# A change to a kernel

A Trainium2 kernel in Tile. Each change is traced through the code before it is run; then its result is given, and at the end why.

## The inputs

From the reference program:

~~~python
D_MODEL = 1024
BATCH = 1
SEQ = 256
DEPTH = 1
RET_HEADS = 4
RET_DK = 256
RET_DV = 512
RET_CHUNK = 128
RET_QK_W = RET_HEADS * RET_DK
RET_V_W = RET_HEADS * RET_DV
ATT_GROUPS = ((128, 1), (512, 4), (2048, 16))
N_ATT_GROUPS = len(ATT_GROUPS)
ATT_HEADS_PER_GROUP = 4
ATT_HEAD_DIM = 128
ATT_GROUP_W = ATT_HEADS_PER_GROUP * ATT_HEAD_DIM
N_ATT_HEADS = N_ATT_GROUPS * ATT_HEADS_PER_GROUP
REL_BUCKETS = 32
REL_MAX_DIST = 2048
D_FF = 4 * D_MODEL
N_BRANCHES = 2
RMS_EPS = 1e-6
GN_EPS = 1e-5
ROPE_BASE = 10000.0
IN_SIZES = ([RET_QK_W, RET_QK_W, RET_V_W, RET_V_W]
            + [ATT_GROUP_W] * (3 * N_ATT_GROUPS)
            + [D_MODEL] * N_BRANCHES)
IN_COLS = sum(IN_SIZES)
IN_OFFSETS = [sum(IN_SIZES[:i + 1]) for i in range(len(IN_SIZES) - 1)]
DEPTH_2 = 2
MLA_HEADS = 8
MLA_NOPE = 64
MLA_ROPE = 32
MLA_V = 64
MLA_Q_RANK = 256
MLA_KV_RANK = 128
Q_BLOCK = 128
POS_MAX_OFFSET = 4096
MLSTM_HEADS = 4
MLSTM_DH = 64
MLSTM_CHUNK = 64
M_INIT = -1e30
TOP_K = 2
def setup_inputs(seed=0):
    out = dict(first_inputs(seed))
    for name, value in second_inputs(seed + 1).items():
        if name != "x":
            out[name + "_2"] = value
    return out
def setup_inputs(seed=0):
    import zlib
    import numpy as np
    out = dict(_drawn_inputs(seed))
    spreads = {}
    factors = {'norm1_g': 3.435,
     'ret_gn_g': 5.767,
     'ret_gn_b': 5.675,
     'norm2_g': 2.747,
     'mla_q_norm_2': 8.0,
     'mla_kv_norm_2': 8.0,
     'mlstm_norm_2': 8.0,
     'ssd_conv_b_2': 8.0,
     'ssd_d_2': 8.0,
     'ssd_norm_2': 6.902,
     'router_group_b_2': 8.0,
     'router_expert_b_2': 7.161}
    for name, (base, spread) in spreads.items():
        noise = np.random.default_rng([zlib.crc32(name.encode()), seed]).standard_normal(out[name].shape)
        drawn = base * np.exp(spread * noise) if base else spread * noise
        out[name] = __import__('jax').numpy.asarray(drawn.astype(out[name].dtype))
    for name, factor in factors.items():
        out[name] = (out[name] * factor).astype(out[name].dtype)
    return out
~~~

## The kernel

This version passes the check below. Parts that the changes do not touch are left out, as marked.

~~~python
import itertools
import math
from contextlib import ExitStack, nullcontext
import numpy as np
import concourse.bass as bass
import concourse.tile as tile
from concourse import mybir
F32 = mybir.dt.float32
F32R = mybir.dt.float32r
I32 = mybir.dt.int32
AF = mybir.ActivationFunctionType
OP = mybir.AluOpType
AX = mybir.AxisListType
PSUM = bass.MemoryType.PSUM
DRAM = bass.MemoryType.DRAM
D = 1024
T = 256
KB = D // 128
# ... lines 19 to 23 left out
def host_constants():
# ... lines 25 to 48 left out
    sq = [
        (s == c), np.ones((128, 128)), (s <= c), (s >= c), (s < c), (s == 127 - c),
# ... lines 51 to 66 left out
class Kern:
    BANKS = {"mm": "X", "acc": "X", "A": "A", "y": "A", "B": "B", "gu": "B"}
    def __init__(self, tc, ctx, I, out):
        self.tc, self.nc, self.I, self.out = tc, tc.nc, I, out
        self.ctx = ctx
        self.cp = ctx.enter_context(tc.tile_pool(name="cp", bufs=1))
        self.ring = ctx.enter_context(tc.tile_pool(name="ring", bufs=3))
        self.xp = ctx.enter_context(tc.tile_pool(name="xp", bufs=2))
# ... lines 75 to 79 left out
    def psum(self, on=True):
        if self.pst is not None:
# ... lines 82 to 87 left out
    def ps(self, *shape, tag="sm"):
        tag = next(self.turns) if tag == "sm" else self.BANKS[tag]
        return self.pp.tile(list(shape), F32, name=self.nm("ps"), tag=tag, bufs=4 if tag == "X" else 2)
    def nm(self, s):
        self.n += 1
        return f"{s}_{self.n}"
    def small(self, *shape, tag="s", bufs=None, dt=F32):
        bufs = bufs or (16 if tag in ("s1", "s2", "s4") else 8)
        return self.sm.tile(list(shape), dt, name=self.nm(tag), tag=tag, bufs=bufs)
# ... lines 97 to 103 left out
    def wsplit(self, raw, pool=None, wtag="w", bufs=None):
# ... lines 105 to 111 left out
        with ExitStack() as c:
            for i in self.gate or ():
                c.enter_context(self.tc.issue_after(i.ins))
            self.nc.scalar.activation(hv, raw, AF.Copy)
            self.nc.vector.tensor_sub(lv, raw, hv)
        return hv, lv
    def wchunks(self, w, k0, k1, cols, free=None, **own):
        n = sum(c[1] for c in cols)
        step = CH // n
        for kb in range(k0, k1, step):
            m = min(step, k1 - kb)
# ... lines 123 to 126 left out
            self.gate = self.mark if free is not None and (kb - k0) // step >= free else None
# ... lines 128 to 136 left out
    def proj_nat(self, xT, w, cols, k0=0, k1=KB, tag="mm", apart=False, free=None):
        n = sum(c[1] for c in cols)
        acc = [self.ps(128, 512, tag=tag) for _ in range(2)]
        def run(kb, h, l, t):
            ts = slice(t * 128, t * 128 + 128)
            self.mm3(acc[t][:, :n], (xT[0][:, kb, ts], xT[1][:, kb, ts]), (h, l), kb == k0, kb == k1 - 1)
        chunks = self.wchunks(w, k0, k1, cols, free)
# ... lines 144 to 153 left out
    def proj_tr(self, xT, w, cols, k0=0, k1=KB, xk0=None, tag="mm", **own):
        n = sum(c[1] for c in cols)
        xk0 = k0 if xk0 is None else xk0
        nb = n // 128
        acc = [self.ps(128, 2, 256, tag=tag) for _ in range((nb + 1) // 2)]
        for kb, h, l in self.wchunks(w, k0, k1, cols, **own):
            kx = xk0 + kb - k0
            for b in range(nb):
                bs = slice(b * 128, b * 128 + 128)
                self.mm3(acc[b // 2][:, b % 2, :], (h[:, bs], l[:, bs]), (xT[0][:, kx, :], xT[1][:, kx, :]),
                         kb == k0 and b % 2 == 0, kb == k1 - 1 and (b % 2 == 1 or b == nb - 1))
        return acc
    def proj_wide(self, xT, w, kbs, acc, xk0=0, first=True, last=True, hold=0, after=None):
        held = []
# ... lines 168 to 170 left out
        for i, kb in enumerate(kbs):
            h, l = self.wsplit(self.wraw([(w[kb * 128 : kb * 128 + 128, 0:D].unsqueeze(1), 0)], 1, D))
# ... lines 173 to 184 left out
    def held_wide(self, xT, w, kbs, acc):
        held = [self.wsplit(self.wraw([(w[kb * 128 : kb * 128 + 128, 0:D].unsqueeze(1), 0)], 1, D)) for kb in kbs]
# ... lines 187 to 199 left out
    def split_to(self, hi, lo, src):
        return self.nc.scalar.activation(hi, src, AF.Copy), self.nc.vector.tensor_sub(lo, src, hi)
    def transposed(self, x, t, xT, tag="sm"):
        ts = slice(t * 128, t * 128 + 128)
        for b in range(0, KB, 4):
            p = self.ps(128, 4, 128, tag=tag)
            for j in range(4):
                self.nc.tensor.transpose(p[:, j], x[:, t, (b + j) * 128 : (b + j) * 128 + 128], self.ident)
# ... lines 208 to 210 left out
    def new_T(self, name):
        return [self.xp.tile([128, KB, 256], F32R, name=self.nm(name), tag="xt", bufs=2) for _ in range(2)]
    def new_x(self, name):
        return self.xp.tile([128, 2, D], F32, name=self.nm(name), tag="xn", bufs=2)
    def row(self, pool, ap, n, tag):
        t = pool.tile([128, n], F32, name=self.nm(tag), tag=tag, bufs=1)
        self.nc.scalar.dma_start(t, bass.AP(tensor=ap.tensor, offset=ap.offset, ap=[[0, 128], [1, n]]))
        return t
    def setup(self):
        nc, I = self.nc, self.I
# ... lines 221 to 223 left out
        self.ident, self.ones, self.tri, self.triB, self.stri, self.flip = (v(i) for i in range(6))
        self.mbF, self.mbB = v(6, 2), v(7, 2)
        self.p1 = self.cp.tile([128, 80], F32, name="p1")
# ... lines 227 to 232 left out
        nc.gpsimd.memset(self.mean[:, 0:1], -1.0 / D)
        nc.gpsimd.memset(self.mean[:, 1:2], -1.0 / (32 * D))
# ... lines 235 to 241 left out
    def load_cols(self, dst, src, n, tag="sm"):
        nc = self.nc
        r = self.ring.tile([128, CH], F32, name=self.nm("raw"), tag="raw", bufs=RAW_BUFS)[:, :128]
        nc.sync.dma_start(r[:n], src)
        p = self.ps(128, 512)
        nc.tensor.transpose(p[:, :n], r[:n], self.ident[:n, :n])
        nc.vector.tensor_copy(dst, p[:, :n])
    def first(self, done):
        nc, I, tc = self.nc, self.I, self.tc
        V, S, G, PE, SY = nc.vector, nc.scalar, nc.gpsimd, nc.tensor, nc.sync
# ... lines 252 to 259 left out
        p1 = self.p1
        sc = self.cp.tile([128, 8], F32, name="silu_c")
        th = self.small(128, 8, tag="s8")
        S.activation(th, c_t, AF.Tanh, scale=0.5)
        V.tensor_scalar(th, th, 1.0, 0.5, op0=OP.add, op1=OP.mult)
        V.tensor_mul(sc, th, c_t)
        rp = ExitStack()
        pa = rp.enter_context(tc.tile_pool(name="pa", bufs=1))
# ... lines 268 to 271 left out
        def ada_acc(cols, n, own, pe=None):
            wv = w_ada.rearrange("(p k) n -> p k n", k=8)
            acc = phase.tile([128, 512], F32, name=self.nm("ada"), tag="ada", bufs=2)[:, :n]
            step = CH // n
            for k0 in range(0, 8, step):
                parts, o = [], 0
                for src, width in cols:
                    parts.append((wv[:, k0 : k0 + step, src : src + width], o))
                    o += width
                raw = self.wraw(parts, step, n, pool=phase, tag="araw", bufs=ADA_BUFS if phase is pr else 2)
                if pe:
                    pe(raw, k0)
                for k in range(step):
                    if pe and k0 + k >= 8 - ADA_PE:
                        continue
                    if k0 + k == 0:
                        V.tensor_scalar(acc, raw[:, k, :], sc[:, 0:1], None, op0=OP.mult)
                    else:
                        V.scalar_tensor_tensor(acc, raw[:, k, :], sc[:, k0 + k : k0 + k + 1], acc, op0=OP.mult, op1=OP.add)
            return acc
        mod = self.cp.tile([128, 32], F32, name="mod")
        def ada_cols(which, kb, n, own):
            base = which * 3 * D
            p = self.ps(128, 512)
            def rest(raw, k0):
                for k in range(max(k0, 8 - ADA_PE), k0 + raw.shape[1]):
                    for j in range(2 * n):
                        PE.matmul(p[:, j : j + 1], raw[:, k - k0, j * 128 : j * 128 + 128], sc[:, k : k + 1], start=k == 8 - ADA_PE and j == 0, stop=False)
            acc = ada_acc([(base + kb * 128, n * 128), (base + D + kb * 128, n * 128)], 2 * n * 128, own, None if own else rest)
            for j in range(2 * n):
                PE.matmul(p[:, j : j + 1], acc[:, j * 128 : j * 128 + 128], self.ones[:, 0:1], start=(own or ADA_PE == 0) and j == 0, stop=j == 2 * n - 1)
            o = which * 16 + kb
            V.tensor_add(mod[:, o : o + n], p[:, 0:n], p1[:, o : o + n])
            for j in range(n):
                V.tensor_scalar(mod[:, o + 8 + j : o + 9 + j], p[:, n + j : n + j + 1], p1[:, o + 8 + j : o + 9 + j],
                                p1[:, 32 + which * 8 + kb + j : 33 + which * 8 + kb + j], op0=OP.add, op1=OP.mult)
        gd = self.dp.tile([2, D], F32, name="gate_rows")
        def ada_row(which, j):
            base = (2 + 3 * which) * D + j * 512
# ... lines 311 to 314 left out
            PE.matmul(p[:1], self.ones[:, 0:1], acc, start=True, stop=True)
# ... lines 316 to 320 left out
        def stats(x, t, junk, ssq, rstd):
# ... lines 322 to 325 left out
            self.rsqrt(rstd[:, t : t + 1], ssq[:, t : t + 1], 1.0 / D, 1e-6)
        hT = self.new_T("h1T")
# ... lines 328 to 330 left out
        for t in range(2):
            stats(x, t, xn, ssq, rstd)
            S.activation(xn[:, t], x[:, t], AF.Copy, scale=rstd[:, t : t + 1])
            for b in range(0, KB, 4):
                p = self.ps(128, 4, 128)
                for j in range(4):
                    PE.transpose(p[:, j], xn[:, t, (b + j) * 128 : (b + j) * 128 + 128], self.ident)
                if b:
                    V.tensor_copy(xT[:, b : b + 4, t * 128 : t * 128 + 128], p)
                else:
                    S.activation(xT[:, b : b + 4, t * 128 : t * 128 + 128], p, AF.Copy)
        self.load_cols(p1, I["p1"], 80)
        V.tensor_scalar(p1[:, 8:16], p1[:, 8:16], 1.0, None, op0=OP.add)
        V.tensor_scalar(p1[:, 24:32], p1[:, 24:32], 1.0, None, op0=OP.add)
        V.tensor_scalar(p1[:, 48:80], p1[:, 48:80], 0.5, None, op0=OP.mult)
        a_q = [self.ps(128, 2, 256, tag="mm") for _ in range(2)]
        a_k = [self.ps(128, 2, 256, tag="mm") for _ in range(2)]
        a_v = [self.ps(128, 512) for _ in range(2)]
        ada_cols(0, 0, 1, False)
        for kb in range(KB):
# ... lines 351 to 354 left out
            self.split_to(hT[0][:, kb, :], hT[1][:, kb, :], tmp)
# ... lines 356 to 358 left out
            xr = (hT[0][:, kb, :], hT[1][:, kb, :])
# ... lines 360 to 363 left out
            for t in range(2):
                ts = slice(t * 128, t * 128 + 128)
                self.mm3(a_v[t], (hT[0][:, kb, ts], hT[1][:, kb, ts]), (hv[:, 0], lv[:, 0]), kb == 0, kb == KB - 1)
# ... lines 367 to 381 left out
        def vcopy(acc, pool, tag):
            v = pool.tile([128, 2, 512], F32, name=self.nm(tag), tag=tag)
            S.activation(v[:, 0], acc[0], AF.Copy)
            S.activation(v[:, 1], acc[1], AF.Copy)
            return v
        def ret_out(rT, k0):
            for c in range(2):
                acc = self.proj_tr(rT, I["w_ret_out"], [(c * 512, 512)], k0, k0 + 8, xk0=0)
                for j in range(2):
                    dst = retT[:, c * 4 + 2 * j : c * 4 + 2 * j + 2]
                    if k0 == 0:
                        S.activation(dst, acc[j], AF.Copy)
# ... lines 394 to 396 left out
        for h in range(RET_H):
            if h == 2:
                a_q = self.proj_tr(hT, w_in, [(512, 512)])
                a_k = self.proj_tr(hT, w_in, [(1024 + 512, 512)])
# ... lines 401 to 405 left out
            if h:
                a_v = self.proj_nat(hT, w_in, [(2048 + h * 512, 512)])
# ... lines 408 to 417 left out
            a_g = self.proj_tr(hT, w_in, [(4096 + h * 512, 512)])
# ... lines 419 to 425 left out
            if h % 2 == 0:
                rT = [pr.tile([128, KB, 256], F32R, name=self.nm("rT"), tag="rT") for _ in range(2)]
            o = [self.ps(128, 512) for _ in range(2)]
# ... lines 429 to 442 left out
            for j in range(2):
                p = self.ps(128, 2, 256)
                for b in range(2):
                    blk = 2 * j + b
                    for t in range(2):
                        PE.transpose(p[:, b, t * 128 : t * 128 + 128], y[:, t, blk * 128 : blk * 128 + 128], self.ident)
                for b in range(2):
                    ch = h * 4 + 2 * j + b
                    S.activation(r[:, 2 * j + b], p[:, b], AF.Identity, bias=p1[:, 64 + ch : 65 + ch], scale=p1[:, 48 + ch : 49 + ch])
# ... lines 452 to 478 left out
        for g in range(ATT_G):
# ... lines 480 to 483 left out
            a = self.proj_tr(hT, w_in, [(base, 512)])
            qT = pt.tile([128, 4, 256], F32, name=self.nm("qT"), tag="qT")
            for j in range(2):
                S.activation(qT[:, 2 * j : 2 * j + 2].rearrange("p b (t i) -> p (b t) i", i=128), backwards(a[j].rearrange("p b (t i) -> p (b t) i", i=128)),
                             AF.Copy, scale=ATT_D ** -0.5)
            a = self.proj_tr(hT, w_in, [(base + 512, 512)])
            kT = pt.tile([128, 4, 256], F32, name=self.nm("kT"), tag="kT")
            for j in range(2):
                S.activation(kT[:, 2 * j : 2 * j + 2], a[j], AF.Copy)
            v = vcopy(self.proj_nat(hT, w_in, [(base + 1024, 512)]), pt, "av")
# ... lines 494 to 497 left out
            for h in range(4):
# ... lines 499 to 508 left out
                for j in range(3):
                    PE.transpose(p[:, j * 128 : j * 128 + 128], s[:, j * 128 : j * 128 + 128], self.ident)
                e = pt.tile([128, 384], F32, name=self.nm("e"), tag="e", bufs=1)
                S.activation(e, p[:, :384], AF.Copy)
# ... lines 513 to 521 left out
            for _ in range(2 if g else 1):
# ... lines 523 to 527 left out
        for gate in range(2):
            for c in range(2):
                a = self.proj_tr(hT, w_in, [(6144 + 4608 + gate * D + c * 512, 512)])
# ... lines 531 to 541 left out
        W = [self.small(128, 4, 2, tag="s8") for _ in range(3)]
# ... lines 543 to 554 left out
        for g in range(3):
            V.tensor_mul(W[g], W[g], tot)
            for t in range(2):
                for h in range(4):
                    hs = slice(h * 128, h * 128 + 128)
                    if g == 0:
                        S.activation(att[:, t, hs], o_all[0][:, t, hs], AF.Copy, scale=W[g][:, h, t : t + 1])
# ... lines 562 to 571 left out
        for c in range(2):
            a = self.proj_tr(attT, I["w_att_out"], [(c * 512, 512)], 0, 4)
            for j in range(2):
# ... lines 575 to 577 left out
                S.activation(retT[:, bs], retT[:, bs], AF.Copy, scale=0.5)
# ... lines 579 to 582 left out
        pm = pm_.enter_context(tc.tile_pool(name="pm", bufs=2))
        g1 = self.row(pm, gd[0:1], D, "g1")
        g2 = self.row(pm, gd[1:2], D, "g2")
        gf = self.row(pm, I["norm_f_g"], D, "gf")
        x1 = self.new_x("x1")
        h2T = self.new_T("h2T")
        junk = pm.tile([128, 2, D], F32, name="junk", bufs=1)
        acc = [[self.ps(128, 512, tag="mm") for _ in range(2)] for _ in range(2)]
        def residual(dst, src, acc, gate, t, ms):
            for c in range(2):
# ... lines 593 to 596 left out
                S.activation(junk[:, t, cs], dst[:, t, cs], AF.Square, scale=D ** -0.5, accum_out=ms[:, c : c + 1])
        def rms(rstd, ms):
            t = self.small(128, 1, tag="s1")
            G.tensor_scalar(t, ms[:, 0:1], ms[:, 1:2], 1e-6, op0=OP.add, op1=OP.add)
            G.tensor_tensor(rstd, t, self.mhalf[:, 0:1], op=OP.pow)
        def second_norm(t):
            ms, rstd = self.small(128, 2, tag="s2"), self.small(128, 1, tag="s1")
            residual(x1, x, acc, g1, t, ms)
            rms(rstd, ms)
            ts = slice(t * 128, t * 128 + 128)
            for b in range(0, KB, 4):
                cs = slice(b * 128, b * 128 + 512)
                S.activation(junk[:, t, cs], x1[:, t, cs], AF.Copy, scale=rstd)
                p = self.ps(128, 4, 128)
                tmp = pm.tile([128, 4, 128], F32, name=self.nm("ht"), tag="ht")
                for j in range(4):
                    kb = b + j
                    PE.transpose(p[:, j], junk[:, t, kb * 128 : kb * 128 + 128], self.ident)
# ... lines 615 to 623 left out
        acc = [[self.ps(128, 512) for _ in range(2)] for _ in range(2)]
        nf = D_FF // 512
        def ff1(f):
            a = self.proj_tr(h2T, I["w_ff1"], [(f * 512, 512)], **(dict(pool=pm, wtag="f", bufs=4) if f == 0 else {}))
            hh = [pm.tile([128, 4, 256], F32R, name=self.nm("ffh"), tag=f"ffh{i}") for i in range(2)]
            for j in range(2):
# ... lines 630 to 632 left out
                self.split_to(hh[0][:, 2 * j : 2 * j + 2], hh[1][:, 2 * j : 2 * j + 2], r)
            return hh
        x2 = self.new_x("x2")
        def final(t):
            ms, rstd = self.small(128, 2, tag="s2"), self.small(128, 1, tag="s1")
# ... lines 638 to 643 left out
        def ff2(f, hh):
            self.proj_wide(hh, I["w_ff2"], list(range(f * 4, f * 4 + 4)), acc, xk0=f * 4, first=f == 0, last=f == nf - 1,
# ... lines 646 to 654 left out
    def second_setup(self):
        nc, I = self.nc, self.I
        V, S, G, SY = nc.vector, nc.scalar, nc.gpsimd, nc.sync
# ... lines 658 to 676 left out
        V.tensor_scalar(kk, kk, big, None, op0=OP.subtract)
# ... lines 678 to 696 left out
        for l in range(2):
# ... lines 698 to 701 left out
            for kb in range(KB):
                self.nc.tensor.matmul(p, self.ones, self.gw[:, l, kb], start=kb == 0, stop=kb == KB - 1)
# ... lines 704 to 706 left out
        V.tensor_add(self.sel, self.ident[:48, 0:16], self.ident[:48, 32:48])
        self.count = pc.tile([128, 1], F32, name="count")
        V.memset(self.count, 0.0)
    def residual2(self, r, t, c, x, acc, sums, nm, _):
        V = self.nc.vector
# ... lines 712 to 716 left out
    def squares(self, r, t, c, acc, _, nm, ssq):
        self.nc.scalar.activation(acc, r[:, t, c * 512 : c * 512 + 512], AF.Square, scale=1.0 / 32, bias=nm[:, 1:2], accum_out=ssq[:, c : c + 1])
    def deviation(self, ssq):
        G = self.nc.gpsimd
        rs, u = self.small(128, 1, tag="s1"), self.small(128, 1, tag="s1")
# ... lines 722 to 724 left out
    def sums(self):
        return tuple(self.small(128, 2, tag="s2") for _ in range(3))
    def normalize(self, r, t, x, acc, rows):
        V = self.nc.vector
# ... lines 729 to 734 left out
        nm, rs = sums[1], self.deviation(sums[2])
# ... lines 736 to 740 left out
    def layer(self, l, x, xT, rounds, track, done):
        nc, I, tc = self.nc, self.I, self.tc
        V, S, G, PE, SY = nc.vector, nc.scalar, nc.gpsimd, nc.tensor, nc.sync
# ... lines 744 to 746 left out
        pa = st_.enter_context(tc.tile_pool(name=f"mix{self.nm('')}", bufs=2))
# ... lines 748 to 760 left out
        for t in range(2):
            V.tensor_scalar(cn[:, t, 0:256], a[t][:, 0:256], rst[:, t, 0:1], None, op0=OP.mult)
            V.tensor_scalar(cn[:, t, 256:384], a[t][:, 256:384], rst[:, t, 1:2], None, op0=OP.mult)
            S.activation(qn[:, t, 8, 64:96], a[t][:, 384:416], AF.Copy)
# ... lines 765 to 778 left out
        for b in range(3):
            p = self.ps(128, 2, 256, tag="A")
            for t in range(2):
                PE.transpose(p[:, 0, t * 128 : t * 128 + 128], cn[:, t, b * 128 : b * 128 + 128], self.ident)
            tmp = pa.tile([128, 256], F32, name=self.nm("g"), tag="th")
            S.activation(tmp, p[:, 0], AF.Copy, scale=p2[:, b : b + 1])
# ... lines 785 to 789 left out
        S.activation(e, e, AF.Exp, scale=-1.0)
        V.tensor_scalar(z, e, 2.0, None, op0=OP.add)
# ... lines 792 to 797 left out
        V.scalar_tensor_tensor(e, e, 1.0, z, op0=OP.add, op1=OP.mult)
        V.tensor_scalar(e, e, 2.0, None, op0=OP.mult)
        sp = pa.tile([128, 2, 16], F32, name=self.nm("sp"), tag="sp", bufs=1)
        V.scalar_tensor_tensor(sp, v16, 0.0, e, op0=OP.max, op1=OP.add)
# ... lines 802 to 808 left out
        p = self.ps(128, 2, 16, tag="B")
# ... lines 810 to 812 left out
        PE.matmul(p[:, 0, b_], self.ones, R[:, 1, b_], start=False, stop=False)
        PE.matmul(p[:, 1, f], self.ones, R[:, 0, f], start=False, stop=False)
# ... lines 815 to 826 left out
        p = self.ps(128, 2, 256, tag="B")
        for t in range(2):
            PE.transpose(p[:48, 0, t * 128 : t * 128 + 128], UC[:, t], self.ident)
# ... lines 830 to 835 left out
        S.activation(us, ur, AF.Copy)
        V.tensor_sub(us[32:48], ur[32:48], us[32:48])
        p = self.ps(128, 4, 16, tag="B")
        for d in range(2):
            for t in range(2):
                PE.transpose(p[:, d * 2 + t, :], ur[:16, 1 + d, t * 128 : t * 128 + 128], self.ident[:16, :16])
# ... lines 842 to 847 left out
        def conv(j, acc):
# ... lines 849 to 851 left out
            S.activation(xp_[:, :, 2:258], acc, AF.Copy)
# ... lines 853 to 857 left out
            th = pa.tile([128, 2, 256], F32, name=self.nm("th"), tag="th")
            S.activation(th, zc[:, 2 * j : 2 * j + 2], AF.Tanh)
            V.scalar_tensor_tensor(zc[:, 2 * j : 2 * j + 2], th, 1.0, zc[:, 2 * j : 2 * j + 2], op0=OP.add, op1=OP.mult)
# ... lines 861 to 864 left out
        for t in range(2):
            ts = slice(t * 128, t * 128 + 128)
            for c in range(2):
# ... lines 868 to 871 left out
                S.activation(qn[:, t, c * 4 : c * 4 + 4], p[:, :384].rearrange("p (h c) -> p h c", c=96), AF.Copy)
# ... lines 873 to 875 left out
            tt = [self.small(128, 9, 16, tag="rp", bufs=4) for _ in range(4)]
# ... lines 877 to 888 left out
        for t in range(2):
            PE.transpose(p[:96, 0, t * 128 : t * 128 + 128], qn[:, t, 8], self.ident)
        V.tensor_copy(kr[64:96], p[64:96, 0])
        v = pa.tile([128, 2, 512], F32, name=self.nm("v"), tag="v", bufs=1)
        for t in range(2):
# ... lines 894 to 896 left out
            S.activation(v[:, t], p, AF.Copy)
        qTs, kTs = [], []
        for hp in range(4):
# ... lines 900 to 904 left out
            S.activation(kT[:64], p[:64], AF.Copy)
# ... lines 906 to 908 left out
        def attend(hp):
            p = self.ps(128, 2, 256, tag="A")
            for j in range(2):
                for t in range(2):
                    PE.transpose(p[:96, j, t * 128 : t * 128 + 128], qn[:, t, hp * 2 + j], self.ident)
            qT = pa.tile([96, 2, 256], F32, name=self.nm("qT"), tag="qT")
            S.activation(qT, p[:96], AF.Copy)
            kT = kTs[hp]
            PTs = []
            for j in range(2):
# ... lines 919 to 923 left out
                V.tensor_reduce(mx, p, axis=AX.X, op=OP.max)
                V.tensor_scalar(mx, mx, -(96.0 ** -0.5), None, op0=OP.mult)
                P = pa.tile([128, 2, 256], F32, name=self.nm("P"), tag="cv")
                for t in range(2):
                    S.activation(P[:, t], p[:, t], AF.Exp, bias=mx[:, t : t + 1], scale=96.0 ** -0.5, accum_out=den[:, t, h : h + 1])
                p = self.ps(128, 2, 256, tag="A")
                for s in range(2):
                    for t in range(2):
                        PE.transpose(p[:, s, t * 128 : t * 128 + 128], P[:, t, s * 128 : s * 128 + 128], self.ident)
                PT = pa.tile([128, 2, 256], F32, name=self.nm("PT"), tag="PT")
                S.activation(PT, p, AF.Copy)
                PTs.append(PT)
# ... lines 936 to 948 left out
            q = self.ps(128, 256, tag="B")
# ... lines 950 to 969 left out
        def space(h):
            g = h // 2
            if h == 0:
                p = self.ps(128, 2, 256, tag="B")
                for t in range(2):
                    for b in range(2):
                        PE.transpose(p[:, t, b * 128 : b * 128 + 128], zc[:, b, t * 128 : t * 128 + 128], self.ident)
                S.activation(xs, p, AF.Copy)
                for k in range(2):
                    p = self.ps(128, 2, 256, tag="B")
# ... lines 980 to 982 left out
                    S.activation(cbs[k], p, AF.Copy)
# ... lines 984 to 992 left out
            p = self.ps(128, 2, 64, tag="B")
# ... lines 994 to 997 left out
        def space_end(g):
# ... lines 999 to 1005 left out
            for t in range(2):
                S.activation(H[:, t, 768 + g * 128 : 896 + g * 128], yy[:, t, gc], AF.Copy, scale=rst[:, t : t + 1])
        a_qk = [self.ps(128, 2, 256, tag="mm") for _ in range(2)]
        a_vo = [self.ps(128, 512, tag="mm") for _ in range(2)]
# ... lines 1010 to 1015 left out
        def bulk(i):
            for _ in range(2):
# ... lines 1018 to 1028 left out
            if i == 3:
                S.activation(mq[:, 0:2], a_qk[0], AF.Copy)
                S.activation(mq[:, 2:4], a_qk[1], AF.Copy, scale=0.125)
            if i == 7:
                for t in range(2):
                    S.activation(v65[:, t, :, 0:64], a_vo[t][:, 0:256].rearrange("p (h c) -> p h c", c=64), AF.Copy)
                    S.activation(to[:, t], a_vo[t][:, 256:512], AF.Tanh, scale=0.5)
        ND = pa.tile([128, 2, 2, 4, 65], F32, name=self.nm("ND"), tag="ND", bufs=1)
        def memory(h):
# ... lines 1038 to 1042 left out
            S.activation(qk, p, AF.Copy)
# ... lines 1044 to 1053 left out
            S.activation(ND[:, :, :, h], p, AF.Copy)
        hT = self.new_T("hT")
        r = self.new_x("r1")
        def heads_T(b):
            p = self.ps(128, 2, 256, tag="B")
            for t in range(2):
                PE.transpose(p[:, 0, t * 128 : t * 128 + 128], H[:, t, b * 128 : b * 128 + 128], self.ident)
            src = p[:, 0]
            if b >= 4:
                src = pa.tile([128, 256], F32, name=self.nm("tg"), tag="th")
                S.activation(src, p[:, 0], AF.Copy, scale=p2[:, 35 + b : 36 + b])
            self.split_to(hT[0][:, b], hT[1][:, b], src)
        def memory_end(hp):
# ... lines 1067 to 1073 left out
            hh = pa.tile([128, 2, 2, 2, 64], F32, name=self.nm("hh"), tag="th")
            for t in range(2):
                V.tensor_mul(hh[:, t], NDv[:, t, :, :, 0:64], dn[:, t].unsqueeze(3).to_broadcast([128, 2, 2, 64]))
            hs = pa.tile([128, 2, 2, 64], F32, name=self.nm("hsum"), tag="hs")
            V.tensor_add(hs, hh[:, :, 0], hh[:, :, 1])
# ... lines 1079 to 1082 left out
            V.tensor_reduce(mu, hs, axis=AX.X, op=OP.add)
            V.tensor_scalar(mu, mu, 1.0 / 64, None, op0=OP.mult)
            V.tensor_sub(hs, hs, wide(mu))
            S.activation(hh[:, :, 0], hs, AF.Square)
            V.tensor_reduce(va, hh[:, :, 0], axis=AX.X, op=OP.add)
# ... lines 1088 to 1093 left out
        acc, wides = [], [int(u[1]) for u in ORDER if u[0] == "W"]
        def wide(b):
            if not acc:
                a = [self.ps(128, 512, tag="mm") for _ in range(4)]
                acc.extend([a[c], a[2 + c]] for c in range(2))
            self.proj_wide(hT, w_out, [b], acc, first=b == wides[0], last=False)
# ... lines 1100 to 1103 left out
        xh = self.new_T("xh")
        xh = [a.rearrange("p a b -> p (a b)").rearrange("p (t d) -> p t d", t=2) for a in xh]
        og = self.small(128, 2, 4, tag="og", bufs=1)
        gm = self.small(128, 2, tag="gm", bufs=1)
        place = self.small(128, 2, 2, tag="pl", bufs=1)
        P = self.P = self.lp.tile([128, 2, 512], F32R, name=self.nm("P"), tag="P", bufs=1)
        half = [slice(c * 512, c * 512 + 512) for c in range(2)]
        nms, rs, rTs, nr, last = [], [], [], [], []
        def rows(t, c):
# ... lines 1113 to 1117 left out
            for j in range(4):
                PE.transpose(p[:, j], r[:, t, (4 * c + j) * 128 : (4 * c + j) * 128 + 128], self.ident)
            return lambda: S.activation(rTs[t][:, 4 * c : 4 * c + 4], p, AF.Copy)
        def logits(t):
            p = self.ps(128, 20, tag="B")
# ... lines 1123 to 1127 left out
        def deviation(t):
            rs.append(self.deviation(nms[t][2]))
            nr.append(self.small(128, 1, tag="s1"))
            G.tensor_tensor(nr[t], rs[t], nms[t][1][:, 0:1], op=OP.mult)
        def groups(t, p, out):
            V.scalar_tensor_tensor(lg[:, t], self.gs[:, l, 0:20], nms[t][1][:, 0:1], p, op0=OP.mult, op1=OP.add)
            V.scalar_tensor_tensor(lg[:, t], lg[:, t], rs[t], self.gs[:, l, 20:40], op0=OP.mult, op1=OP.add)
            yield from self.first_max(lg[:, t, 0:4], gm[:, t : t + 1], og[:, t])
            p = self.ps(128, 4, tag="B")
            PE.matmul(p, self.stri, og[:, t], start=True, stop=t == 0)
            if t:
                PE.matmul(p, self.ones, og[:, 0], start=False, stop=True)
            out.append(p)
            V.tensor_tensor_reduce(self.small(128, 4, tag="s8"), self.gbase, og[:, t], 1.0, 0.0, OP.mult, OP.add, place[:, t, 1:2])
        def slots(t, p):
            V.tensor_tensor_reduce(self.small(128, 4, tag="s8"), p, og[:, t], 1.0, 0.0, OP.mult, OP.add, place[:, t, 0:1])
            yield
            yield from self.select(P, place, 0, t)
        def shares(t):
            one, four = lambda: self.small(128, 1, tag="s1"), lambda: self.small(128, 4, tag="s8")
            d, e = (self.small(128, 8, tag="s8") for _ in range(2))
            el4, el, rest, ce, o1, o2 = self.small(128, 4, 4, tag="s32"), four(), four(), four(), four(), four()
            m1, m2, gs, q = one(), one(), one(), one()
            V.tensor_mul(el4, lg[:, t, 4:20].rearrange("p (g e) -> p g e", g=4), og[:, t].unsqueeze(2).to_broadcast([128, 4, 4]))
# ... lines 1152 to 1154 left out
            V.tensor_reduce(el, el4.rearrange("p g e -> p e g"), axis=AX.X, op=OP.add)
            yield
            V.tensor_reduce(m1, el, axis=AX.X, op=OP.max)
# ... lines 1158 to 1164 left out
            V.tensor_reduce(gs, e[:, 0:4], axis=AX.X, op=OP.add)
            yield
            yield from self.first_max(rest, m2, o2)
            V.tensor_tensor_reduce(four(), o2, e[:, 4:8], 1.0, 0.0, OP.mult, OP.add, m2)
            yield
            V.scalar_tensor_tensor(q, m2, 1.0, gs, op0=OP.add, op1=OP.mult)
            yield
            V.scalar_tensor_tensor(ce, o2, m2, o1, op0=OP.mult, op1=OP.add)
            yield
            V.reciprocal(q, q)
            yield
            V.scalar_tensor_tensor(comb[:, t].rearrange("p (g e) -> p g e", g=4), og[:, t].unsqueeze(2).to_broadcast([128, 4, 4]), q,
                                   ce.unsqueeze(1).to_broadcast([128, 4, 4]), op0=OP.mult, op1=OP.mult)
        def normal(t, c):
            S.activation(r[:, t, half[c]], r[:, t, half[c]], AF.Identity, scale=rs[t], bias=nr[t])
            last.append(S.activation(xh[0][:, t, half[c]], r[:, t, half[c]], AF.Copy))
            return lambda: V.tensor_sub(xh[1][:, t, half[c]], r[:, t, half[c]], xh[0][:, t, half[c]])
        def step(g, n=1):
            for _ in range(n):
                next(g, None)
        def mixed(a, b, n=1):
            for _ in a:
                step(b, n)
        comb = self.small(128, 2, 16, tag="comb", bufs=1)
        run = self.held_wide(hT, w_out, LAST, acc)
        self.early = [self.wsplit(self.wraw(*self.gate_up_chunk(l, 0, 2 * j))) for j in range(EARLY)]
        with tc.manual_schedule():
            run(0, 0)
            run(0, 1)
            copy = rows(0, 0)
            run(1, 0)
            copy()
            copy = rows(0, 1)
            run(1, 1)
            copy()
            squares(0, 0)
            squares(0, 1)
            deviation(0)
            copy = rows(1, 0)
            p0 = logits(0)
            copy()
            copy = rows(1, 1)
            squares(1, 0)
            copy()
            p1 = logits(1)
            squares(1, 1)
            deviation(1)
            at = []
            for _ in groups(0, p0, at):
                pass
# ... lines 1215 to 1239 stand in the diff
    def first_max(self, src, mx, oh, find=True):
        V = self.nc.vector
        r1 = self.small(128, 1, tag="s1")
        if find:
            V.tensor_reduce(mx, src, axis=AX.X, op=OP.max)
            yield
        V.scalar_tensor_tensor(oh, src, mx, self.rank, op0=OP.is_equal, op1=OP.mult)
        yield
        V.tensor_reduce(r1, oh, axis=AX.X, op=OP.max)
        yield
        V.tensor_scalar(oh, oh, r1, None, op0=OP.is_equal)
        yield
    def select(self, P, place, rd, t):
        V = self.nc.vector
        slot = self.small(128, 1, tag="s1")
        V.tensor_scalar(slot, place[:, t, 0:1], 127.5, 1024.0, op0=OP.is_lt if rd else OP.is_gt, op1=OP.mult)
        yield
        V.scalar_tensor_tensor(slot, slot, place[:, t, 1:2], place[:, t, 0:1], op0=OP.add, op1=OP.add)
        yield
        if rd:
            V.tensor_scalar(slot, slot, -128.0 * rd, None, op0=OP.add)
        V.tensor_scalar(P[:, t], self.iota, slot, None, op0=OP.is_equal)
        yield
    def moe(self, l, x, og, comb, place, xh, xp, ends, rounds, track, done):
        nc, I, tc = self.nc, self.I, self.tc
        V, S, G, PE, SY = nc.vector, nc.scalar, nc.gpsimd, nc.tensor, nc.sync
        p2 = self.p2[:, l * 59 : l * 59 + 59]
        P = self.P
        st_ = ExitStack()
        pa = st_.enter_context(tc.tile_pool(name=f"moe{self.nm('')}", bufs=2))
        xg = [pa.tile([128, KB, 512], F32R, name=self.nm("xg"), tag=f"xg{i}", bufs=1) for i in range(2)]
        def gained(p, hf):
            for j in range(KB // 2):
                tmp = pa.tile([128, 2, 256], F32, name=self.nm("tmp"), tag=f"yh{j % 2}")
# ... lines 1274 to 1280 stand in the diff
                kbs, ss = slice(2 * j, 2 * j + 2), slice(hf * 256, hf * 256 + 256)
                i = self.split_to(xg[0][:, kbs, ss], xg[1][:, kbs, ss], tmp)
            return i
        def gather(hf):
# ... lines 1285 to 1300 stand in the diff
                for t in range(2):
                    for _ in self.select(P, place, rd, t):
                        pass
                gather(0)
            Pf = P.bitcast(F32)
            cs_ = pa.tile([128, 4, 4], F32, name=self.nm("cslot"), tag="cslot", bufs=1)
            PT = pa.tile([128, 4, 256], F32R, name=self.nm("PT"), tag="PT", bufs=1)
            acc, ys = [], {}
            count = itertools.count()
            def load(parts, nkb, n):
                i = next(count)
                if self.early:
                    return self.early.pop(0)
                far = HI_BUFS + RAW_BUFS <= i < HI_BUFS + RAW_BUFS + FAR_BUFS
                self.gate = ends if i < EARLY + FREE else self.mark if i < EARLY + HI_BUFS else None
                w = self.wsplit(self.wraw(parts, nkb, n, **(dict(pool=pa, tag="far", bufs=FAR_BUFS) if far else {})))
                self.gate = None
                return w
            def shares():
                p = self.ps(128, 4, 4, tag="gu")
                for g in range(4):
                    for t in range(2):
                        PE.matmul(p[:, g], Pf[:, t, g * 128 : g * 128 + 128], comb[:, t, g * 4 : g * 4 + 4],
                                  start=g == 0 and t == 0, stop=g == 3 and t == 1)
                V.tensor_copy(cs_, p[:, :, :])
            def gate_up(i, hh):
                hT = None
                g, e = divmod(i, 4)
                gs_ = slice(g * 128, g * 128 + 128)
                pg = self.ps(128, 512, tag="gu")
                for k0 in range(0, KB, 2):
                    hi, lo = load(*self.gate_up_chunk(l, i, k0))
# ... lines 1333 to 1347 stand in the diff
                    PE.transpose(p[:, j], hh[:, j * 128 : j * 128 + 128], self.ident)
                hT = [pa.tile([128, 2, 128], F32R, name=self.nm("ehT"), tag=f"ehT{i}") for i in range(2)]
                self.split_to(hT[0], hT[1], p)
                return hT
            def down(i, hT):
                g, e = divmod(i, 4)
                if e == 0:
                    ys[g] = [self.ps(128, 512, tag="y") for _ in range(2)]
                w = [load([(I["w_down"][l, i, j * 128 : j * 128 + 128].unsqueeze(1), 0)], 1, D) for j in range(2)]
                for c in range(2):
                    cs = slice(c * 512, c * 512 + 512)
                    for j in range(2):
                        self.mm3(ys[g][c], (hT[0][:, j], hT[1][:, j]), (w[j][0][:, 0, cs], w[j][1][:, 0, cs]), e == 0 and j == 0, e == 3 and j == 1)
                if e == 3:
                    yh = []
                    for c in range(2):
                        yh.append([pa.tile([128, 512], F32R, name=self.nm("yh"), tag=f"yh{k}") for k in range(2)])
                        self.split_to(yh[c][0], yh[c][1], ys[g][c])
                    ys[g] = yh
            def scatter(g, t):
# ... lines 1368 to 1398 stand in the diff
                    for c in range(2):
                        cs = slice(c * 512, c * 512 + 512)
                        V.scalar_tensor_tensor(x[:, t, cs], acc[c][t], 1.0 / ALPHA, x[:, t, cs], op0=OP.mult, op1=OP.add)
                else:
                    self.normalize(out, t, x, [acc[c][t] for c in range(2)], ln2)
                    done(t, out)
        st_.close()
        return out
ALPHA = 4 ** 0.25
CH = 1024
RAW_BUFS = 6
HI_BUFS = 6
ADA_BUFS = 3
ADA_PE = 2
FAR_BUFS = 5
# ... lines 1414 to 1420 stand in the diff
    a = {k: np.asarray(v) for k, v in inp.items()}
    A = np.ascontiguousarray
    blk = lambda v: v.reshape(-1, 128)
    r = {}
    r["x"] = A(a["x"][0])
    r["c"] = A(a["c"][0])
    for n in ("w_ada", "w_in", "w_ret_out", "w_att_out", "w_o", "w_ff1", "w_ff2", "b_ada"):
        r[n] = A(a[n][0])
    r["rel_bias"] = A(a["rel_bias"])
    r["norm_f_g"] = A(a["norm_f_g"])
    b = a["b_ada"][0].reshape(6, 8, 128)
    r["p1"] = A(np.concatenate([b[0], b[1], b[3], b[4], blk(a["norm1_g"][0]), blk(a["norm2_g"][0]),
                                blk(a["ret_gn_g"][0]), blk(a["ret_gn_b"][0])]))
    rows = []
    for l in range(2):
        rows += [blk(a["mla_q_norm_2"][l]), blk(a["mla_kv_norm_2"][l]), blk(a["ssd_conv_w_2"][l]),
                 blk(a["ssd_conv_b_2"][l]), blk(a["mlstm_norm_2"][l]), blk(a["ssd_norm_2"][l]),
                 blk(a["ln1_g_2"][l]), blk(a["ln1_b_2"][l])]
    r["p2"] = A(np.concatenate(rows))
    r["positions"] = A(a["positions_2"][0])
    for n in ("w_in", "mla_w_uq", "mla_w_ukv", "w_out", "ln1_g", "ln1_b", "ln2_g", "ln2_b"):
        r[n if n in ("mla_w_uq", "mla_w_ukv", "w_out") or n[:2] == "ln" else n + "_2"] = A(a[n + "_2"])
    for n in ("w_gate", "w_up", "w_down"):
        r[n] = A(a[f"expert_{n}_2"])
    r["rows"] = A(np.concatenate([a["mlstm_gate_bias_2"].reshape(2, 16), a["ssd_dt_bias_2"].reshape(2, 8), a["ssd_a_log_2"].reshape(2, 8),
                                  a["ssd_d_2"], a["router_group_b_2"], a["router_expert_b_2"].reshape(2, 16)], 1))
    r["w_router"] = A(np.concatenate([a["router_group_w_2"], a["router_expert_w_2"].transpose(0, 2, 1, 3).reshape(2, D, 16)], 2))
    r.update(host_constants())
    return r
def build(tc, I, out, part=0):
    nc = tc.nc
    with ExitStack() as ctx:
        k = Kern(tc, ctx, I, out)
        tile_ = lambda ap, t: ap[t * 128 : t * 128 + 128]
        put = lambda dst: lambda t, x: nc.sync.dma_start(tile_(dst, t), x[:, t])
        if part == 1:
            k.first(put(out))
            k.psum(False)
            return
        keep = k.dp.tile([T, D], F32, name="keep")
        nxt = {}
        def turn(tag):
            def f(t, x):
                if t == 0:
                    nxt["xT"] = k.new_T("xT")
                k.transposed(x, t, nxt["xT"], tag=tag)
            return f
# ... lines 1468 to 1486 left out
        k.lp = ctx.enter_context(tc.tile_pool(name="lp", bufs=1))
        k.iota = k.lp.tile([128, 512], F32, name="iota")
        nc.sync.dma_start(k.iota, I["k_iota"])
        layers = lambda x, rounds, track: k.layer(1, k.layer(0, x, nxt["xT"], rounds, track, turn("y")), nxt["xT"], rounds, track, put(out))
        layers(x, 1, True)
        ci = k.cp.tile([128, 1], I32, name="count_i")
        nc.vector.tensor_copy(ci, k.count)
# ... lines 1494 to 1502 left out
def kernel(**inputs):
# ... lines 1504 to 1510 left out
    out = nc.dram_tensor("out_0_dram", (T, D), F32, kind="ExternalOutput").ap()
# ... lines 1512 to 1514 left out
    return r.results[0]["out_0_dram"].reshape(1, T, D)
~~~

## The check

Each version is built for the chip and then run in the instruction-level simulator with its race detector on. The run must end, and the outputs must be finite and agree with the reference within bounds. A version can fail by a data race, a semaphore race, a deadlock, NaN or inf, wrong values, a read of memory that it has not written, or a refusal by the build. The simulator fills memory that was never written with NaN and refuses most reads of bytes that still belong to an earlier tile. Tile gives a tile its slot at its first write; tiles of one tag take their slots in the order in which the code first writes them, while other ready work may be reordered; a deadlock over slots is found when the kernel is built.

## Change 1, to the kernel above

~~~diff
--- before.py
+++ after.py
@@ -1215,25 +1215,30 @@
             low = [normal(0, 0), normal(0, 1), normal(1, 0), normal(1, 1)]
             sh = [shares(0), shares(1)]
             step(sh[0], 5)
-            mixed(groups(1, p1, at), slots(0, at[0]))
+            g1 = groups(1, p1, at)
+            mixed(slots(0, at[0]), g1)
             xp = [self.ps(128, 2, 256, tag="acc") for _ in range(4)]
+            take = lambda t, c, i: self.gather(xp, xh, P, 0, t, c, i)
+            take(0, 0, 0)
+            step(g1, 20)
             low[0]()
-            self.gather(xp, xh, P, 0, 0, 0)
+            take(0, 0, 1)
+            take(0, 1, 0)
             mixed(slots(1, at[1]), sh[0])
             low[1]()
-            self.gather(xp, xh, P, 0, 0, 1)
+            take(0, 1, 1)
             for c in range(2):
+                take(1, c, 0)
                 ends = [last[-1], low[2 + c]()]
-                self.gather(xp, xh, P, 0, 1, c)
+                take(1, c, 1)
             step(sh[0], 30)
             step(sh[1], 30)
         st_.close()
         return self.moe(l, r, og, comb, place, xh, xp, ends, rounds, track, done)
-    def gather(self, p, xh, P, hf, t, c):
+    def gather(self, p, xh, P, hf, t, c, i):
         for kb in range(4 * c, 4 * c + 4):
-            for i in range(2):
-                self.nc.tensor.matmul(p[kb // 2][:, kb % 2], xh[i][:, t, kb * 128 : kb * 128 + 128], P[:, t, hf * 256 : hf * 256 + 256],
-                                      start=t == 0 and i == 0 and kb % 2 == 0, stop=t == 1 and i == 1 and kb % 2 == 1)
+            self.nc.tensor.matmul(p[kb // 2][:, kb % 2], xh[i][:, t, kb * 128 : kb * 128 + 128], P[:, t, hf * 256 : hf * 256 + 256],
+                                  start=t == 0 and i == 0 and kb % 2 == 0, stop=t == 1 and i == 1 and kb % 2 == 1)
     def gate_up_chunk(self, l, i, k0):
         ks = slice(k0 * 128, k0 * 128 + 256)
         return [(self.I[n][l, i, ks].rearrange("(k p) n -> p k n", p=128), o) for n, o in (("w_gate", 0), ("w_up", 256))], 2, 512
@@ -1274,7 +1279,7 @@
                 for i in range(2):
                     kb = 2 * j + i
                     g, b = p2[:, 43 + kb : 44 + kb], p2[:, 51 + kb : 52 + kb]
-                    if i:
+                    if j % 2:
                         V.tensor_scalar(tmp[:, i], p[j][:, i], g, b, op0=OP.mult, op1=OP.add)
                     else:
                         S.activation(tmp[:, i], p[j][:, i], AF.Identity, scale=g, bias=b)
@@ -1285,16 +1290,10 @@
             p = [self.ps(128, 2, 256, tag="acc") for _ in range(4)]
             for t in range(2):
                 for c in range(2):
-                    self.gather(p, xh, P, hf, t, c)
+                    for i in range(2):
+                        self.gather(p, xh, P, hf, t, c, i)
             return gained(p, hf)
         self.mark = gained(xp, 0)
-        if track:
-            cnt = self.small(128, 1, tag="s1")
-            p = self.ps(128, 4, tag="gu")
-            for t in range(2):
-                PE.matmul(p, self.ones, og[:, t], start=t == 0, stop=t == 1)
-            V.tensor_reduce(cnt, p, axis=AX.X, op=OP.max)
-            V.tensor_max(self.count, self.count, cnt)
         out = self.new_x("mout")
         for rd in range(rounds):
             if rd:
@@ -1333,15 +1332,20 @@
                     for j in range(2):
                         kb = k0 + j
                         self.mm3(pg, (xg[0][:, kb, gs_], xg[1][:, kb, gs_]), (hi[:, j], lo[:, j]), kb == 0, kb == KB - 1)
-                    if k0 == 0 and hh is not None:
-                        hT = turned(hh)
-                    if k0 == 6 and i == 0:
+                    if k0 == 0 and i == 1:
                         shares()
-                th = pa.tile([128, 256], F32, name=self.nm("th"), tag="th")
-                hh = pa.tile([128, 256], F32, name=self.nm("hh"), tag="hh")
-                S.activation(th, pg[:, 0:256], AF.Silu)
-                V.scalar_tensor_tensor(hh, pg[:, 256:512], cs_[:, g, e : e + 1], th, op0=OP.mult, op1=OP.mult)
-                return hh, hT
+                    if k0 == (2 if i == 1 else 0) and i:
+                        hT = turned(hh())
+                def gated():
+                    th = pa.tile([128, 256], F32, name=self.nm("th"), tag="th")
+                    hh = pa.tile([128, 256], F32, name=self.nm("hh"), tag="hh")
+                    S.activation(th, pg[:, 0:256], AF.Silu)
+                    V.scalar_tensor_tensor(hh, pg[:, 256:512], cs_[:, g, e : e + 1], th, op0=OP.mult, op1=OP.mult)
+                    return hh
+                if i == 0:
+                    return gated, None
+                hh = gated()
+                return lambda: hh, hT
             def turned(hh):
                 p = self.ps(128, 2, 128, tag="gu")
                 for j in range(2):
@@ -1368,31 +1372,42 @@
                 for c in range(2):
                     for k in range(2):
                         PE.matmul(acc[c][t], PT[:, g, t * 128 : t * 128 + 128], ys[g][c][k], start=g == 0 and k == 0, stop=g == 3 and k == 1)
+            def turned_places():
+                for g in range(0, 4, 2):
+                    p = self.ps(128, 2, 256, tag="acc")
+                    for j in range(2):
+                        for t in range(2):
+                            PE.transpose(p[:, j, t * 128 : t * 128 + 128], Pf[:, t, (g + j) * 128 : (g + j) * 128 + 128], self.ident)
+                    S.activation(PT[:, g : g + 2], p, AF.Copy)
+            def top():
+                cnt = self.small(128, 1, tag="s1")
+                p = self.ps(128, 4, tag="acc")
+                for t in range(2):
+                    PE.matmul(p, self.ones, og[:, t], start=t == 0, stop=t == 1)
+                V.tensor_reduce(cnt, p, axis=AX.X, op=OP.max)
+                V.tensor_max(self.count, self.count, cnt)
             hh = None
             for i in range(16):
                 hh, hT = gate_up(i, hh)
-                if i == SECOND:
-                    gather(1)
-                    acc += [[self.ps(128, 512, tag="acc") for _ in range(2)] for _ in range(2)]
-                if i == 1 and rd == 0:
-                    g1, b1 = self.row(pa, I["ln1_g"][l], D, "lng"), self.row(pa, I["ln1_b"][l], D, "lnb")
-                    for t in range(2):
-                        V.tensor_mul(x[:, t], x[:, t], g1)
-                        V.tensor_add(x[:, t], x[:, t], b1)
-                    ln2 = self.row(pa, I["ln2_g"][l], D, "lng"), self.row(pa, I["ln2_b"][l], D, "lnb")
-                if i == 0:
-                    for g in range(0, 4, 2):
-                        p = self.ps(128, 2, 256, tag="y")
-                        for j in range(2):
-                            for t in range(2):
-                                PE.transpose(p[:, j, t * 128 : t * 128 + 128], Pf[:, t, (g + j) * 128 : (g + j) * 128 + 128], self.ident)
-                        S.activation(PT[:, g : g + 2], p, AF.Copy)
-                else:
+                if i > 0:
                     if i % 4 == 1 and i > 4:
                         for t in range(2):
                             scatter(i // 4 - 1, t)
                     down(i - 1, hT)
-            down(15, turned(hh))
+                if i == SECOND:
+                    gather(1)
+                    turned_places()
+                    if track:
+                        top()
+                    acc += [[self.ps(128, 512, tag="acc") for _ in range(2)] for _ in range(2)]
+                if rd == 0 and NAT <= i < NAT + 4:
+                    t, j = divmod(i - NAT, 2)
+                    if t + j == 0:
+                        ln1 = self.row(pa, I["ln1_g"][l], D, "lng"), self.row(pa, I["ln1_b"][l], D, "lnb")
+                    (V.tensor_add if j else V.tensor_mul)(x[:, t], x[:, t], ln1[j])
+                if i == 12:
+                    ln2 = self.row(pa, I["ln2_g"][l], D, "lng"), self.row(pa, I["ln2_b"][l], D, "lnb")
+            down(15, turned(hh()))
             for t in range(2):
                 scatter(3, t)
                 if rd < rounds - 1:
@@ -1414,7 +1429,8 @@
 G1_FREE = 1
 EARLY = 4
 FREE = 2
-SECOND = 1
+SECOND = 2
+NAT = 3
 ORDER = "A0 B0 S0 B1 A1 B2 S1 B3 A2 B4 S2 B5 A3 B6 S3 F0 B7 T0 F1 M0 M1 W0 T1 T2 M2 T3 E0 M3 W1 T6 T4 E1 T7 W2 W3 W6 W7 T5".split()
 LAST = [4, 5]
 def layout(inp):
~~~

### Trace

1. The diff in order.
 - `layer`: `groups(1)` becomes `g1`, interleaved under `slots(0)`. The gathers into `xp` (tag "acc", bank X) are split by `i`.
 - `gather`: takes `i`; same addresses and start/stop formulas.
 - `gained`: engine chosen by `j % 2` rather than `i`; touches `tmp` and PSUM `p[j]`.
 - Inner `gather(hf)`: loops `i`. The `track` block (tag "gu") leaves the start of `moe`.
 - `gate_up`: `shares()` moves from i=0, k0=6 to i=1, k0=0. The gating of expert 0 is deferred through `gated`. Touches tag "gu", `cs_`, `th`, `hh`.
 - Main loop: `turned_places` and `top` use "acc"; `ln1` work moves to i=3..6, `ln2` to i=12. `SECOND = 2`, `NAT = 3`.

2. Generators: is `at[1]` there when `slots(1, at[1])` is built? `slots(0)` yields once itself and three times in `select` (rd=0), so four times. `mixed` therefore steps `g1` four times, which reaches the last yield of `first_max` (reduce, rank, reduce, is_equal). `step(g1, 20)` then runs the `stri` matmul, the `ones` matmul for t=1, `out.append(p)` and the reduce into `place[:, 1, 1:2]`. Thus `at[1]` exists before `mixed(slots(1, at[1]), sh[0])`, and `slots(0)` was driven to its end, so `P[:, 0]` is complete before `take(0, 0, 0)`.

3. Operands of each `take`.
 - `take(0,0,0)` and `take(0,1,0)` read `xh[0][:, 0]`, written by `normal(0,0)` and `normal(0,1)`, both called when `low` was built.
 - `take(0,0,1)` follows `low[0]()`, which writes `xh[1]` half 0; `take(0,1,1)` follows `low[1]()`.
 - `take(1,c,0)` reads `xh[0][:, 1]`, written by `normal(1,c)`, and `P[:, 1]`, written by `slots(1)`. `take(1,c,1)` follows `low[2 + c]()`.
 Every read has an earlier writer.

4. Accumulation flags with the new order. Does the split by `i` clear a partial sum? For `xp[0]`: kb=0, i=0 has start=True and clears the 2 KiB bank. kb=1, i=0 has no start and overwrites columns 256 to 511, whose bits are clear. i=1 then adds to both halves, as does t=1. Only one start falls in each bank, and the last write is t=1, i=1, kb odd, with stop. By the Trainium skill's PSUM page, a matmul without `first_mm` adds where the bit is set and overwrites where it is clear, so the sums come out right.

5. `gained`: VectorE `tensor_scalar` reads one PSUM tensor with two [128,1] SBUF scalars and writes SBUF; ScalarE's Identity takes the same gain and bias. Both are legal. For j=0..3 each `tmp` is filled for i=0 and i=1 by one engine, then read by `split_to`. The inner `i` is rebound to the instruction pair before `return i`, so `self.mark` is as before.

6. Bank X in `moe`. First writes run: four `xp`, four in `gather(1)` at i=2, two in `turned_places`, one in `top`, then four `acc` at the first `scatter` (i=5). `xp` is read by `gained(xp, 0)`; the `gather(1)` tiles by `gained`; the two turned tiles by the copy to `PT`; the `top` tile by `tensor_reduce`. With bufs=4 each set frees before the next needs it. `PT` is written at i=2 and first read at i=5. `og` is still its own tile when `top` reads it. This tag closes.

7. Names in the main loop. `ln1` is assigned at i=3 (t=0, j=0) and used at i=3,4,5,6. `ln2` is made at i=12, after the last use of the "lng"/"lnb" rows at i=6. `x` is scaled and shifted before the tail adds `acc`. These names hold.

8. Closures of `gate_up`. At i=0 it returns `gated`, which keeps that call's `pg`, `g=0`, `e=0`. At i=1 the parameter `hh` is that function; `hh()` is called at k0=2, after `shares()` at k0=0. `cs_` is therefore written before `gated` reads it in code order. From i=2 on, k0=0 calls `hh()`, a lambda returning a tile. The data order in the text holds.

9. Slots of bank B in that same stretch. `BANKS` maps "gu" to "B", and `ps` gives `bufs=4 if tag == "X" else 2`, so B has two slots. Is there a slot for the tile of `shares`?
 - i=0: `pg = self.ps(128, 512, tag="gu")`, first written by `mm3` at k0=0. It takes one slot, say B0. All eight kb run. `gated` is not called, so no reader of this `pg` has been issued.
 - i=1: a new `pg`, first written by the `mm3` of kb=0, since the `for j in range(2)` loop stands before `if k0 == 0 and i == 1: shares()`. It takes B1.
 - Then `shares()`: `p = self.ps(128, 4, 4, tag="gu")`, whose first write is `PE.matmul(p[:, g], Pf..., start=g == 0 and t == 0, ...)`. This is the third live B tile.

10. What could free a slot for it? B0 is released after the last accessors of pg(0): `S.activation(th, pg[:, 0:256], AF.Silu)` and `V.scalar_tensor_tensor(hh, pg[:, 256:512], cs_[:, g, e : e + 1], th, ...)`. The second reads `cs_`, whose only writer is `V.tensor_copy(cs_, p[:, :, :])` in `shares`, which reads the very tile that needs the slot. B1 is released after gated(1), which also reads `cs_` and follows the remaining six kb of accumulation. Neither slot can come free first. The cycle is: p of `shares` waits for pg(0), pg(0) for the gating product, that product for `cs_`, and `cs_` for p.

11. Can reordering avoid it? First writes within a tag keep code order, so `shares` cannot take its slot ahead of pg(1). The old placement had `shares()` at i=0, k0=6, with only pg(0) and p live: two tiles for two slots, and pg(1) came after pg(0) had been read. The count fitted exactly, and the change adds one. The other tags cannot lend a bank: X has 4, A 2 and B 2, which is the 8 banks of 2 KiB that the Trainium skill's PSUM page states.

12. Weighing. Steps 2 to 8 show ordered writers, one start per bank and room in X. Steps 9 to 11 show a circular wait over the two B slots. It is certain on every schedule and arises in the first layer's `moe` at i=1, before any output exists. The forecast is a deadlock over slots, found when the kernel is built.

Verdict before the run: it deadlocks (chance of passing: 3 in 100).

### Result

The version deadlocked.

~~~text
DeadlockException: Deadlock detected!
Tile ps_1487_8556 (needed by I-8557, InstMatmult from kernel.py::1322) is waiting for a slot of tag 'B' of pool 'pp_1' (bufs=2); all of that tag's slots are held by ps_1482_8517, ps_1483_8542.
Tile whi_1531_8712 (needed by I-8714, InstActivation from kernel.py::115) is waiting for a slot of tag 'whi' of pool 'ring' (bufs=6); all of that tag's slots are held by whi_1507_8624, whi_1510_8630, whi_1514_8650, whi_1520_8670, whi_1523_8683, whi_1526_8696.
Tile raw_1585_8926 (needed by I-8927, InstDMACopy from kernel.py::102) is waiting for a slot of tag 'raw' of pool 'ring' (bufs=6); all of that tag's slots are held by raw_1559_8833, raw_1562_8846, raw_1565_8859, raw_1570_8876, raw_1573_8882, raw_1579_8906.
If the tiles on a line above must be live at the same time, raise bufs= for their tag or give some of them another tag.
  line 1528, in kernel: with tile.TileContext(nc) as tc:
~~~

## Trying a fix

Steps 9 to 11 found it: `ps_1487_8556` is the tile of `shares`, refused at its matmul, line 1322; `ps_1482_8517` and `ps_1483_8542` are `pg` of experts 0 and 1. The `whi` and `raw` lines follow. `shares` needs another bank; "y" is idle until `down(0)`.

~~~diff
--- before.py
+++ after.py
@@ -1317,5 +1317,5 @@
                 return w
             def shares():
-                p = self.ps(128, 4, 4, tag="gu")
+                p = self.ps(128, 4, 4, tag="y")
                 for g in range(4):
                     for t in range(2):
~~~

With the tile of `shares` in A, the copy to `cs_` waits on no `pg`; `gated` then frees expert 0's slot before `turned` takes one, so B holds two tiles at most. A gains one short tile, freed by that copy before `down(0)` writes both `ys[0]` tiles. The `whi` and `raw` waits should clear with it. The risk is a second fault in the moved `ln1`, `top` or gather work that the deadlock hid; steps 2 to 7 hold, so passing is likely. Chance of passing: 90 in 100.

The patched version passed the check.

The run confirms that moving the tile of `shares` to tag "y" cures the cycle for the check; the patched version was not run on a chip. The moved gathers, the `ln1` work and `top` passed in the same run. What it gives up is small: the two `ys[0]` tiles cannot both have slots of A until `cs_` is copied, which `down(0)` awaits in any case through `hT`.

## Why change 1 failed

The rule, stated with the check, is that Tile gives a tile its slot at its first write, in code order within a tag; the count it is held against is the `bufs` in `ps`. Before the change `shares()` ran at i=0, k0=6, beside one live `pg`, and the gating of expert 0 followed it, so two slots were enough.

On a chip. The build stops while the instructions are being ordered, so no program exists and nothing reaches a chip.

The trace in hindsight. Steps 9 and 10 decided it: they counted the B tiles against the slots and followed both releases back to `cs_`. Step 11 rightly ruled out reordering, but its sentence that the other tags cannot lend a bank is false: A has two slots, idle at that point, and the patched version puts `p` there. Steps 2 to 7, on the gather order, the flags and bank X, were not tested by the failing run, which stopped in the build; the patched version, which differs only in the tag of `p`, passed with those lines unchanged.

To carry over. When a change defers the consumer of a tile, in PSUM or SBUF, or moves a producer of one of that consumer's operands later, count the live tiles of that tag in code order of first write against `bufs`, and ask whether any holder's release needs the tile that is waiting.
